# A change to a kernel

A Trainium2 kernel in Tile for eight cores. Each change is traced through the code before it is run; then its result is given, and at the end why.

## The inputs

From the reference program:

~~~python
D_MODEL = 1024
BATCH = 1
SEQ = 256
DEPTH = 2
SSM_WIDTH = D_MODEL // 2
SSM_GROUP = 16
SSM_GROUPS = SSM_WIDTH // SSM_GROUP
SSM_STATE = 64
DT_MIN = 1e-3
DT_MAX = 1e-1
N_Q_HEADS = 8
N_KV_HEADS = 2
HEAD_DIM = 64
GQA_GROUP = N_Q_HEADS // N_KV_HEADS
CMP_BLOCK = 32
CMP_STRIDE = 16
CMP_HIDDEN = 256
SEL_BLOCK = 64
N_SEL = 16
WINDOW = 512
Q_BLOCK = 128
ROPE_THETA = 10000.0
N_NSA_BRANCH = 3
D_FF = 2816
CONV_WIDTH = 3
RMS_EPS = 1e-6
NEG_INF = -1e30
FORCE_BONUS = 1e4
Q_WIDTH = N_Q_HEADS * HEAD_DIM
KV_WIDTH = N_KV_HEADS * HEAD_DIM
IN_SPLITS = (SSM_WIDTH, Q_WIDTH, KV_WIDTH, KV_WIDTH, KV_WIDTH, KV_WIDTH, KV_WIDTH, KV_WIDTH, N_Q_HEADS * N_NSA_BRANCH, D_MODEL, D_MODEL)
IN_WIDTH = sum(IN_SPLITS)
kernel_name = 'hybrid_s5_nsa_convffn'
~~~

The reference program's inputs, by name, type and shape, before any split over the cores:

~~~text
x: bfloat16 [1, 256, 1024]
norm_mix: bfloat16 [2, 1024]
w_in: bfloat16 [2, 1024, 3864]
ssm_a_re: bfloat16 [2, 32, 64]
ssm_a_im: bfloat16 [2, 32, 64]
ssm_log_dt: bfloat16 [2, 32]
ssm_b_re: bfloat16 [2, 32, 64, 16]
ssm_b_im: bfloat16 [2, 32, 64, 16]
ssm_c_re: bfloat16 [2, 32, 16, 64]
ssm_c_im: bfloat16 [2, 32, 16, 64]
ssm_d: bfloat16 [2, 512]
ssm_w_glu: bfloat16 [2, 512, 1024]
cmp_pe_k: bfloat16 [2, 32, 64]
cmp_w1_k: bfloat16 [2, 2048, 256]
cmp_b1_k: bfloat16 [2, 256]
cmp_w2_k: bfloat16 [2, 256, 64]
cmp_pe_v: bfloat16 [2, 32, 64]
cmp_w1_v: bfloat16 [2, 2048, 256]
cmp_b1_v: bfloat16 [2, 256]
cmp_w2_v: bfloat16 [2, 256, 64]
w_branch_ssm: bfloat16 [2, 512, 1024]
w_branch_nsa: bfloat16 [2, 512, 1024]
w_out: bfloat16 [2, 1024, 1024]
norm_ffn: bfloat16 [2, 1024]
w_ffn_in: bfloat16 [2, 1024, 5632]
ffn_conv_w: bfloat16 [2, 3, 2816]
ffn_conv_b: bfloat16 [2, 2816]
w_ffn_out: bfloat16 [2, 2816, 1024]
norm_final: bfloat16 [1024]
~~~

## The kernel

This version passes the check below. Parts that the changes do not touch are left out, as marked.

~~~python
import math
import numpy as np
import ml_dtypes
from concourse import mybir
import concourse.bass as bass
from concourse.kernels.custom_comms.mesh import tile_mesh_allgather_device, tile_mesh_alltoall_device
BF = mybir.dt.bfloat16
F32 = mybir.dt.float32
HF = mybir.dt.float16
ACT = mybir.ActivationFunctionType
ALU = mybir.AluOpType
AX = mybir.AxisListType
G8 = [list(range(8))]
NEG = -1e30
R8 = ("core_a", "core_b", "hbm")
R4 = ("core_b", "hbm")
MAGIC = 12582912.0
DEPTH = 1.6
DEPTH0 = 4.0
NWARM = 16
NWARM0 = 7
NWARM2 = 8
NWARM3 = 4
NWARM4 = 10
TWO_PI = 6.283185307179586
# ... lines 26 to 43 left out
def _consts():
    p = np.arange(128)
    ident = np.eye(128)
    R = np.zeros((128, 128))
# ... lines 48 to 67 left out
    cosT = np.tile(np.cos(ang).T, (4, 1))
    sinT = np.tile(np.sin(ang).T, (4, 1))
# ... lines 70 to 86 left out
    tt = np.tile(np.arange(256, dtype=np.float32)[None, :], (128, 1))
# ... lines 88 to 94 left out
def kernel(tc, ins, outs):
    nc = tc.nc
    out = outs[0]
    L = 2
    ET = mybir.EngineType
    c0n, cbn, off, crn, ctn, gmn = _consts()
    NCB = cbn.shape[1]
# ... lines 102 to 114 left out
    with tc.sbuf_pool(name="wp", bufs=1) as wp, tc.sbuf_pool(name="sp", bufs=1) as sp, \
# ... lines 116 to 118 left out
        def ps(shape=(128, 512), dt=F32, name="ps"):
            return pp.tile(list(shape), dt, name=name, tag="ps")
# ... lines 121 to 123 left out
        def dma(o, i, cost=0.8):
            d = nc.sync.dma_start(out=o, in_=i)
            while gates:
                tc.add_manual_dep(d.ins, gates.pop().ins.name,
                                  mybir.DependencyInfo(mybir.DependencyClass.Sync, mybir.DependencyReason.DATA), reason="gate")
            ahead = 0.0
            for prev, c in reversed(dmas):
                if ahead >= depth[0] - 0.01:
                    tc.add_manual_dep(d.ins, prev.ins.name,
# ... lines 133 to 137 left out
        def dma_s(o, i):
            return nc.sync.dma_start(out=o, in_=i)
        xin = sp.tile([32, 1024], BF, name="xin")
        dma(xin[:], ins["x"][0, bass.ds(pid * 32, 32), :], 0.2)
        c0 = wp.tile([128, 256], BF, name="c0")
        dma(c0[:], c0_d[:, :], 0.2)
        IDN, ONES = c0[:, 0:128], c0[:, 128:256]
        W = [dict() for _ in range(L)]
        for l in range(L):
            w = W[l]
            w["in"] = wp.tile([128, 8, 520], BF, name=f"win{l}")
            w["w1"] = wp.tile([128, 8, 256], BF, name=f"w1{l}")
            w["w2"] = wp.tile([128, 2, 2, 64], BF, name=f"w2{l}")
            w["g"] = wp.tile([128, 8, 256], BF, name=f"wg{l}")
        def win(l, kind):
            wi = ins["w_in"][l].rearrange("(k p) c -> p k c", p=128)
            t = W[l]["in"]
            o, off_, n = {"q": (0, pid * 64 + 512, 64), "kc": (64, kvh * 64 + 1024, 64), "ks": (128, kvh * 64 + 1280, 64),
                          "kw": (192, kvh * 64 + 1536, 64), "u": (256, pid * 64, 64), "vc": (320, kvh * 64 + 1152, 64),
                          "vs": (384, kvh * 64 + 1408, 64), "vw": (448, kvh * 64 + 1664, 64), "gt": (512, pid * 3 + 1792, 3)}[kind]
            dma(t[:, :, o:o + n], wi[:, :, bass.ds(off_, n)], 0.73 if n > 3 else 0.45)
        def load_w1(l, between=()):
            for kv, nme in enumerate("kv"):
                s = ins["cmp_w1_" + nme][l].rearrange("(s d) c -> d s c", d=64)
                dma(W[l]["w1"][64 * kv:64 * kv + 64], s, 0.73)
                if between:
                    between[kv]()
        def load_w2(l, only=None):
            for kv, nme in enumerate("kv"):
                if only not in (None, kv):
                    continue
                dma_s(W[l]["w2"][:, kv], ins["cmp_w2_" + nme][l].rearrange("(s h) d -> h s d", h=128))
        def load_g(l, ks=(0, 4)):
            wi = ins["w_in"][l].rearrange("(k p) c -> p k c", p=128)
            for kk in ks:
                dma(W[l]["g"][:, kk:kk + 4, :], wi[:, kk:kk + 4, bass.ds(pid * 256 + 1816, 256)], 0.73)
        def load_big(l, names, between=None):
            for nme, src, kt in (("glu", "ssm_w_glu", 4), ("bn", "w_branch_nsa", 4), ("bs", "w_branch_ssm", 4), ("out", "w_out", 8)):
                if nme not in names:
                    continue
                W[l][nme] = wp.tile([128, kt, 1024], BF, name=f"w{nme}{l}", tag=f"w{nme}")
                s = ins[src][l].rearrange("(k p) c -> p k c", p=128)
                for k in range(kt):
                    dma(W[l][nme][:, k:k + 1, :], s[:, k:k + 1, :])
                    if between:
                        between.pop(0)()
        def load_fi(l, abs_):
            if abs_[0] == 0:
                W[l]["fi"] = wp.tile([128, 8, 2, 352], BF, name=f"wfi{l}", tag="wfi")
            s = ins["w_ffn_in"][l].rearrange("(k p) c -> p k c", p=128)
            for ab in abs_:
                for kk in range(0, 8, 4):
                    dma(W[l]["fi"][:, kk:kk + 4, ab, :], s[:, kk:kk + 4, bass.ds(pid * 352 + 2816 * ab, 352)], 1.09)
        def load_fo(l, fs):
            if fs[0] == 0:
                W[l]["fo"] = wp.tile([128, 3, 1024], BF, name=f"wfo{l}", tag="wfo")
            s = ins["w_ffn_out"][l]
            for f in fs:
                n = 128 if f < 2 else 96
                dma(W[l]["fo"][0:n, f, :], s[128 * f:128 * f + n])
        rowsA = sp.tile([16, 128], BF, name="rowsA")
        rowsS = sp.tile([8, 128], BF, name="rowsS")
        ldt = sp.tile([4, 2], BF, name="ldt")
        rowsL = sp.tile([4, 2, 64], BF, name="rowsL")
        pe_n = sp.tile([8, L, 128], BF, name="pe_n")
        Bn = sp.tile([128, 2, L, 2, 16], BF, name="Bn")
        Cn = sp.tile([64, 2, L, 64], BF, name="Cn")
        rowsB = sp.tile([8, 128], BF, name="rowsB")
        rowsD = sp.tile([2, 64], BF, name="rowsD")
# ... lines 207 to 213 left out
        ctt = wp.tile([128, 258], F32, name="ctt")
        dma(ctt[:], ct_d[:, :], 0.4)
        win(0, "kc")
        cr = wp.tile([128, 512], HF, name="cr")
        COS, SIN = cr[:, 0:256], cr[:, 256:512]
        cb = wp.tile([128, NCB], BF, name="cb")
        C = {k: cb[:, a:b] for k, (a, b) in off.items()}
        NC1 = off["cmk"][1]
        gmask = wp.tile([128, 8], F32, name="gmask")
        rows3 = sp.tile([48, 128], BF, name="rows3")
        nc.vector.memset(rows3[:], 0.0)
        def small3(i):
# ... lines 226 to 229 left out
            elif i < 5:
                f = i - 2
                n = 128 if f < 2 else 96
                dma_s(rows3[24 + 6 * f:30 + 6 * f, 0:n], ins["ffn_conv_w"].rearrange("l j c -> (l j) c")[:, 128 * f:128 * f + n])
            else:
                f = i - 5
                n = 128 if f < 2 else 96
                dma_s(rows3[42 + 2 * f:44 + 2 * f, 0:n], ins["ffn_conv_b"][:, 128 * f:128 * f + n])
        def gate(inst):
            gates.append(inst)
        def load_group0():
            def dma_b(ri):
                dma_s(Bn[:, ri], ins["ssm_b_" + ("re", "im")[ri]].rearrange("l (t g) p h -> (g p) l t h", t=2))
            def dma_c(ri):
                dma_s(Cn[:, ri], ins["ssm_c_" + ("re", "im")[ri]].rearrange("l g h p -> (g h) l p"))
# ... lines 245 to 268 left out
        dm = sp.tile([128, 1], F32, name="dm")
        nc.vector.memset(dm[:], 1.0)
        dmo = sp.tile([128, 1], F32, name="dmo")
        epst = sp.tile([128, 1], F32, name="epst")
        nc.vector.memset(epst[:], 1e-6)
        halfpi = sp.tile([128, 1], F32, name="halfpi")
        nc.vector.memset(halfpi[:], math.pi / 2)
        one1 = sp.tile([1, 1], F32, name="one1")
        nc.vector.memset(one1[:], 1.0)
        zero = sp.tile([128, 256], BF, name="zero")
        nc.gpsimd.memset(zero[:], 0.0)
        cs_s, pcz, vcz, apad = [], [], [], []
        for l in range(L):
            for lst, shp, nme in ((cs_s, [128, 4, 16], "csend"), (pcz, [128, 2, 128], "pc"), (vcz, [128, 64], "vc"), (apad, [128, 3, 258], "apad")):
                t = sp.tile(shp, HF, name=f"{nme}{l}")
                nc.gpsimd.memset(t[:], 0.0)
                lst.append(t)
        def table(func):
            act(out=dmo[:], in_=dm[:], func=func)
        wps = pw.tile([128, 512], F32, name="wps")
        def warm(n):
            for _ in range(n):
                mm(wps[:, 0:256], lhsT=IDN, rhs=c0[:], start=True, stop=True)
        table(ACT.Sqrt)
        id16 = wp.tile([128, 128], HF, name="id16")
        nc.vector.tensor_copy(out=id16[:], in_=IDN)
        xT = rp.tile([128, 8, 32], F32, name="xT", tag="xT")
# ... lines 296 to 299 left out
        colA = wp.tile([128, 16], F32, name="colA")
# ... lines 301 to 303 left out
        class Rms:
            def __init__(self, gcol, name, dt=HF, rows=False):
                self.rows = rows
                self.gcol, self.name, self.dt = gcol, name, dt
                self.sq = [rp.tile([128, 4, 32], BF, name="sq", tag=f"sq{j}") for j in range(2)]
                self.xg = [rp.tile([128, 4, 32], dt if rows else F32, name="xg", tag=f"xg{j}") for j in range(2)]
                self.s = ps((32, 1) if rows else (128, 32))
            def part(self, k0, x):
                n = x.shape[1]
                self.pre(k0, x)
                self.acc(k0, n)
            def pre(self, k0, x):
                n = x.shape[1]
                j, o = k0 // 4, k0 % 4
                act(out=self.sq[j][:, o:o + n], in_=x, func=ACT.Square)
                tt_(out=self.xg[j][:, o:o + n], in0=x, in1=self.gcol[:, k0:k0 + n].unsqueeze(2).to_broadcast([128, n, 32]), op=ALU.mult)
            def acc(self, k0, n):
                for k in range(k0, k0 + n):
                    if self.rows:
                        mm(self.s[:], lhsT=self.sq[k // 4][:, k % 4, :], rhs=ONES[:, 0:1], start=k == 0, stop=k == 7)
                        continue
                    mm(self.s[:], lhsT=ONES, rhs=self.sq[k // 4][:, k % 4, :], start=k == 0, stop=k == 7)
            def finish(self, nwarm):
                warm(nwarm)
                rs = rp.tile([128, 32], F32, name="rs", tag="rs")
                act(out=rs[:], in_=self.s[:], func=ACT.Sqrt, scale=1.0 / 1024, bias=epst[:])
                nc.vector.reciprocal(out=rs[:], in_=rs[:])
                h = [sp.tile([128, 4, 32], self.dt, name=f"{self.name}{j}") for j in range(2)]
                for j in range(2):
                    self.last = tt_(out=h[j][:], in0=self.xg[j][:], in1=rs[:].unsqueeze(1).to_broadcast([128, 4, 32]), op=ALU.mult)
                return h
        def allgather_h(h, name):
            ha = [rp.tile([128, 4, 8, 32], HF, name=f"{name}{j}", tag=f"hT{j}") for j in range(2)]
            with tc.collective(replica_groups=G8, shared_outs=[ha[0][:], ha[1][:]], sems=2) as cc:
                incs = [cc.remote_dma_broadcast_einops(ha[j][:], h[j][:], remote_sem=cc.sems[j], repeat="R p k t -> S p k R t") for j in range(2)]
                for j in range(2):
                    cc.wait_inc(cc.sems[j], incs[j], acquire=[ha[j][:]])
            return lambda k: ha[k // 4][:, k % 4]
        rm = Rms(colA[:, 0:8], "h_m0")
        warm(4)
        for j in range(2):
            rm.part(4 * j, xT[:, 4 * j:4 * j + 4])
        cols2 = wp.tile([128, 12], F32, name="cols2")
        den = sp.tile([128, 4], F32, name="den")
        dtm = sp.tile([128, 4], F32, name="dtm")
        hm = rm.finish(8)
        hT = allgather_h(hm, "hT_m0")
        gate(rm.last)
        load_group0()
        nc.vector.tensor_copy(out=rowsL[:], in_=ldt[:].unsqueeze(2).to_broadcast([4, 2, 64]))
        pt2 = ps((128, 12), BF)
        nc.tensor.transpose(pt2[:, 0:8], rowsS[:], IDN[0:8, 0:8])
        nc.tensor.transpose(pt2[:, 8:12], rowsL[:].rearrange("a g p -> a (g p)"), IDN[0:4, 0:4])
        warm(NWARM0)
        nc.vector.tensor_copy(out=cols2[:], in_=pt2[:])
        table(ACT.Exp)
        sm = {}
        def S4(nme):
            if nme not in sm:
                sm[nme] = sp.tile([128, 4], F32, name="s4" + nme)
            return sm[nme][:]
# ... lines 365 to 378 left out
        SC = 6.2831845
# ... lines 380 to 383 left out
        BT, CT, DD = [None] * L, [None] * L, [None] * L
        def prep_tables(l):
            prep_tables_a(l, *prep_tables_d(l))
        def prep_tables_d(l):
            tb = wp.tile([128, 2, 3, 256], HF, name=f"tab{l}")
            ph = r1.tile([128, 2, 256], F32, name="ph", tag=f"ph{l}")
            pr = r1.tile([128, 2, 256], F32, name="pr", tag=f"pr{l}")
            for T in range(2):
                th = sm["th"][:, 2 * l + T:2 * l + T + 1]
                ts_(out=pr[:, T, :], in0=ctt[:, 0:256], scalar1=th, scalar2=MAGIC, op0=ALU.mult, op1=ALU.add)
            ts_(out=pr[:], in0=pr[:], scalar1=MAGIC, scalar2=None, op0=ALU.subtract)
            for T in range(2):
                th = sm["th"][:, 2 * l + T:2 * l + T + 1]
                stt_(out=ph[:, T, :], in0=ctt[:, 0:256], scalar=th, in1=pr[:, T, :], op0=ALU.mult, op1=ALU.subtract)
            return tb, ph, pr
        def prep_tables_a(l, tb, ph, pr):
            act(out=pr[:], in_=ph[:], func=ACT.Abs)
            act(out=tb[:, :, 1, :], in_=ph[:], func=ACT.Sin, scale=SC)
            act(out=tb[:, :, 0, :], in_=pr[:], func=ACT.Sin, scale=-SC, bias=halfpi[:])
            if l == 0:
                act(out=tb[:, :, 2, :], in_=ph[:], func=ACT.Sin, scale=-SC)
            tabs.append((tb[:, :, 0, :], tb[:, :, 1, :], tb[:, :, 2, :]))
        def prep_B(l, eng=nc.gpsimd):
            bb = rp.tile([128, 2, 2, 16], F32, name="bb", tag="bb")
            tmp = rp.tile([128, 2, 2, 16], F32, name="btmp", tag="btmp")
            blk = rp.tile([128, 2, 2, 64], HF, name="blk", tag="blk")
            bt = wp.tile([64, 2, 2, 128], HF, name=f"BT{l}")
# ... lines 411 to 423 left out
        def prep_B1(l, bb, blk, eng):
            for ri in range(2):
                eng.tensor_tensor(out=blk[:, :, ri, :].rearrange("p t (g h) -> p t g h", h=16),
                    in0=bb[:, ri].unsqueeze(2).to_broadcast([128, 2, 4, 16]),
                    in1=C["bm"].rearrange("p (t g h) -> p t g h", t=2, h=16), op=ALU.mult)
        def prep_B2(l, blk, bt):
            pt = ps((64, 4, 128), HF)
            for j in range(4):
                nc.tensor.transpose(pt[:, j, :], blk[:, j // 2, j % 2, :], id16[:])
            nc.vector.tensor_copy(out=bt[:].rearrange("p a b c -> p (a b) c"), in_=pt[:])
            BT[l] = bt
        def prep_colsD():
            pt = ps((64, 2), BF)
            nc.tensor.transpose(pt[:], rowsD[:], IDN[0:2, 0:2])
            nc.vector.tensor_copy(out=colsD[:], in_=pt[:])
        def prep_C(l):
            cblk = rp.tile([64, 2, 2, 128], BF, name="cblk", tag="cblk")
            for ri in range(2):
                for T in range(2):
                    stt_(out=cblk[:, T, ri, :].rearrange("p (g s) -> p g s", g=2),
                         in0=Cn[:, ri, l, :].unsqueeze(1).to_broadcast([64, 2, 64]), scalar=1.0 if ri == 0 else -1.0,
                         in1=C["cmk"].rearrange("p (t g s) -> p t g s", t=2, g=2)[0:64, T], op0=ALU.mult, op1=ALU.mult)
            dd = wp.tile([64, 64], BF, name=f"dd{l}")
            ts_(out=dd[:], in0=IDN[0:64, 0:64], scalar1=colsD[:, l:l + 1], scalar2=None, op0=ALU.mult)
            DD[l] = dd
            return cblk
        def prep_C2(l, cblk):
            ct_ = wp.tile([128, 2, 2, 64], BF, name=f"CT{l}")
            pt = ps((128, 4, 64), BF)
            for j in range(4):
                nc.tensor.transpose(pt[:, j, :], cblk[:, j // 2, j % 2, :], IDN[0:64, 0:64])
            nc.vector.tensor_copy(out=ct_[:].rearrange("p a b c -> p (a b) c"), in_=pt[:])
            CT[l] = ct_
        cols3 = wp.tile([128, 48], F32, name="cols3")
        colsB = wp.tile([128, 2, L, 2], F32, name="colsB")
        colsD = wp.tile([64, 2], F32, name="colsD")
        gid = wp.tile([128, 2, 128], HF, name="gid")
        def prep_small():
            pt = ps((128, 26), BF)
            nc.tensor.transpose(pt[:, 0:8], rowsB[:], IDN[0:8, 0:8])
            for l in range(L):
                nc.tensor.transpose(pt[:, 8 + 8 * l:16 + 8 * l], pe_n[:, l, :], IDN[0:8, 0:8])
            for l in range(L):
                peT = wp.tile([128, 8], F32, name=f"peT{l}")
                nc.vector.tensor_copy(out=peT[:], in_=pt[:, 8 + 8 * l:16 + 8 * l])
                W[l]["peT"] = peT
            nc.vector.tensor_copy(out=colsB[:].rearrange("p v l h -> p (v l h)"), in_=pt[:, 0:8])
        def prep_cols3():
            pt = ps((128, 48), BF)
            nc.tensor.transpose(pt[:], rows3[:], IDN[0:48, 0:48])
            nc.vector.tensor_copy(out=cols3[:], in_=pt[:])
        tq0 = prep_tables_d(0)
        gt_ = nc.gpsimd.tensor_tensor
        def coeffs():
            gt_(out=S4("abr"), in0=S4("mag"), in1=S4("cs"), op=ALU.mult)
            gt_(out=S4("abi"), in0=S4("mag"), in1=S4("sn"), op=ALU.mult)
            nc.gpsimd.tensor_scalar(out=S4("abr"), in0=S4("abr"), scalar1=1.0, scalar2=None, op0=ALU.subtract)
            gt_(out=S4("t3"), in0=S4("abr"), in1=lr, op=ALU.mult)
            gt_(out=S4("t4"), in0=S4("abi"), in1=li, op=ALU.mult)
            gt_(out=S4("t5"), in0=S4("abi"), in1=lr, op=ALU.mult)
            gt_(out=S4("t6"), in0=S4("abr"), in1=li, op=ALU.mult)
            gt_(out=S4("t3"), in0=S4("t3"), in1=S4("t4"), op=ALU.add)
            gt_(out=S4("t5"), in0=S4("t5"), in1=S4("t6"), op=ALU.subtract)
            gt_(out=S4("fr"), in0=S4("t3"), in1=den[:], op=ALU.mult)
            gt_(out=S4("fi"), in0=S4("t5"), in1=den[:], op=ALU.mult)
        coeffs()
        bx0 = prep_B(0, nc.vector)
        def projs(groups, hT, wt, rows=None):
            p = [ps((128, 256)) for _ in groups]
            def half(g, j):
                lo, hi = groups[g]
                for k in range(4 * j, 4 * j + 4):
                    mm(p[g][0:hi - lo, :], lhsT=wt[:, k, lo:hi], rhs=hT(k), start=k == 0, stop=k == 7)
            for g in range(len(groups)):
                half(g, 0)
            for g in range(len(groups)):
                half(g, 1)
            return p
        def proj(lo, hi, hT, wt):
            return projs([(lo, hi)], hT, wt)[0]
        for l in range(L):
# ... lines 505 to 509 left out
            uT = rp.tile([64, 256], HF, name="uT", tag="uT")
            act(out=uT[:], in_=pC[0:64, :], func=ACT.Copy)
            kvs = r1.tile([128, 15, 8], F32, name="kvs", tag="kvs")
            kvc = r1.tile([128, 15, 8], HF, name="kvc", tag="kvc")
            def mine(t):
                return t.rearrange("p (m e) -> p m e", e=8)[:, bass.ds(r4, 29), :][:, 0:29:2, :]
            act(out=kvs[64:128], in_=mine(pC[64:128, :]), func=ACT.Copy)
            pcA = rp.tile([128, 256], HF, name="rpc", tag="rpc")
            psA = rp.tile([128, 256], HF, name="rps", tag="rps")
            tt_(out=pcA[:], in0=pA[:], in1=COS, op=ALU.mult)
            tt_(out=psA[:], in0=pA[:], in1=SIN, op=ALU.mult)
            bs = [r1.tile([128, 2, 256], HF, name=f"bs{T}", tag=f"bs{T}") for T in range(2)]
            m1 = [r1.tile([128, 2, 256], HF, name=f"m1{T}", tag=f"m1{T}") for T in range(2)]
            m2 = [r1.tile([128, 2, 256], HF, name=f"m2{T}", tag=f"m2{T}") for T in range(2)]
            pcB = rp.tile([128, 256], HF, name="rpc", tag="rpc")
            psB = rp.tile([128, 256], HF, name="rps", tag="rps")
            def bproj(between=None):
                b_ = [ps((128, 2, 256)) for _ in range(2)]
                for T in range(2):
                    for ri in range(2):
                        mm(b_[T][:, ri, :], lhsT=BT[l][:, T, ri, :], rhs=uT[:], start=True, stop=True)
                act(out=bs[0][:], in_=b_[0][:], func=ACT.Copy)
                if between:
                    between()
                act(out=bs[1][:], in_=b_[1][:], func=ACT.Copy)
            def modulate(T, eng):
                t2_ = eng.tensor_tensor
                if T == 1:
# ... lines 538 to 542 left out
                    for o in ops[1:]:
                        tc.add_manual_dep(o.ins, sent[0].ins.name,
# ... lines 545 to 550 left out
            def addpe():
                nc.gpsimd.tensor_tensor(out=kvc[:], in0=kvs[:], in1=w["peT"][:].unsqueeze(1).to_broadcast([128, 15, 8]), op=ALU.add)
            def keyrope():
                qc = ps((128, 256))
                mm(qc[0:64, :], lhsT=C["SIk"], rhs=pcA[:], start=True, stop=False)
                mm(qc[0:64, :], lhsT=C["SRk"], rhs=psA[:], start=False, stop=True)
                act(out=kvs[0:64], in_=mine(qc[0:64, :]), func=ACT.Copy)
                if l > 0:
                    addpe()
            hid = rp.tile([128, 4, 16], HF, name="hid", tag="hid")
            h1 = rp.tile([128, 4, 16], F32, name="h1", tag="h1")
            h2 = rp.tile([128, 4, 16], F32, name="h2", tag="h2")
            h3 = rp.tile([128, 4, 16], F32, name="h3", tag="h3")
            csend = cs_s[l]
            crecv = sp.tile([128, 8, 4, 16], HF, name=f"crecv{l}")
            wv = [r1.tile([128, 2, 256], HF, name=f"wv{T}", tag=f"wv{T}") for T in range(2)]
            Q = r1.tile([128, 256], HF, name="Q", tag="Q")
            K = r1.tile([128, 256], HF, name="K", tag="K")
            def scan(T, ri):
                nc.vector.tensor_tensor_scan(out=wv[T][:, ri, :], data0=sm["mag"][:, 2 * l + T:2 * l + T + 1].to_broadcast([128, 256]),
                                             data1=m1[T][:, ri, :], initial=0.0, op0=ALU.mult, op1=ALU.add)
            def vproj(i):
                for k in range(8):
                    mm(vp[:, i, 0:131], lhsT=hT(k)[:, 4 * i:4 * i + 4, :].rearrange("p s t -> p (s t)"), rhs=wt[:, k, 384:515], start=k == 0, stop=k == 7)
            negm = [rp.tile([128, 1], F32, name=f"negm{j}", tag=f"negm{j}") for j in range(4)]
            negc = rp.tile([128, 2], F32, name="negc", tag="negc")
            sums = [rp.tile([128, 2], F32, name=f"sums{j}", tag=f"sums{j}") for j in range(2)]
            sumc = rp.tile([128, 2], F32, name="sumc", tag="sumc")
            P = [r1.tile([128, 384], HF, name=f"P{j}", tag=f"P{j}") for j in range(2)]
            V = r1.tile([128, 2, 128], HF, name="V", tag="V")
            gt = rp.tile([128, 2, 3], F32, name="gt", tag="gt")
            wts = [rp.tile([128, 2], F32, name=f"wts{j}", tag=f"wts{j}") for j in range(3)]
            gtc = rp.tile([128, 2], F32, name="gtc", tag="gtc")
            dg = [r1.tile([128, 2, 128], HF, name=f"dg{j}", tag=f"dg{j}") for j in range(3)]
            PT = [r1.tile([128, 384], HF, name=f"PT{j}", tag=f"PT{j}") for j in range(2)]
            PTc = r1.tile([128, 256], HF, name="PTc", tag="PTc")
            e1 = [r1.tile([128, 2, 256], HF, name=f"e1{j}", tag=f"e1{j}") for j in range(2)]
            e2 = [r1.tile([128, 2, 256], HF, name=f"e2{j}", tag=f"e2{j}") for j in range(2)]
            rng = ((0, 128), (128, 384))
            sent = []
            def compress():
# ... lines 592 to 597 left out
                if l == 0:
                    nc.vector.tensor_copy(out=csend[:, 0:2, 0:15], in_=hk[:, :, 0:15])
                else:
                    act(out=csend[:, 0:2, 0:15], in_=hk[:, :, 0:15], func=ACT.Copy)
                sent.append(nc.vector.tensor_copy(out=csend[:, 2:4, 0:15], in_=hv[:, :, 0:15]))
                tile_mesh_allgather_device(tc, crecv[:].rearrange("p r a n -> p r (a n)"), csend[:].rearrange("p a n -> p (a n)"), "R p f -> S p R f", replica_groups=G8)
            def hsum():
                hs = ps((128, 4, 16))
                for r in range(8):
                    mm(hs[:].rearrange("p a n -> p (a n)"), lhsT=gid[:, r // 4, :], rhs=crecv[:, r].rearrange("p a n -> p (a n)"), start=r == 0, stop=r == 7)
                b1 = colsB[:, :, l, :].unsqueeze(3).to_broadcast([128, 2, 2, 16])
                tt_(out=h1[:].rearrange("p (v h) n -> p v h n", v=2), in0=hs[:].rearrange("p (v h) n -> p v h n", v=2), in1=b1, op=ALU.add)
                tt_(out=h2[:], in0=h1[:], in1=h1[:], op=ALU.mult)
                stt_(out=h2[:], in0=h2[:], scalar=1.0 / 0.044715, in1=h1[:], op0=ALU.add, op1=ALU.mult)
                act(out=h3[:], in_=h2[:], func=ACT.Tanh, scale=0.7978845608028654 * 0.044715)
            def hidden():
                stt_(out=hid[:], in0=h3[:], scalar=1.0, in1=h1[:], op0=ALU.add, op1=ALU.mult)
            def qproj():
                qq = ps((128, 256))
                mm(qq[:], lhsT=C["SIq"], rhs=pcA[:], start=True, stop=False)
                mm(qq[:], lhsT=C["SRq"], rhs=psA[:], start=False, stop=True)
                act(out=Q[:], in_=qq[:], func=ACT.Copy, scale=0.125)
            def kproj():
                kk = ps((128, 256))
                mm(kk[:], lhsT=IDN, rhs=pcB[:], start=True, stop=False)
                mm(kk[:], lhsT=C["R"], rhs=psB[:], start=False, stop=True)
                act(out=K[:], in_=kk[:], func=ACT.Copy)
            def ropeB(pB):
                tt_(out=pcB[:], in0=pB[:], in1=COS, op=ALU.mult)
                tt_(out=psB[:], in0=pB[:], in1=SIN, op=ALU.mult)
            S = []
            def scores_mm():
                for b in range(2):
                    hs = slice(64 * b, 64 * b + 64)
                    s_ = ps((128, 384))
                    mm(s_[:], lhsT=IDN, rhs=C["mfull"], start=True, stop=False)
                    mm(s_[:, 0:128], lhsT=Q[hs, 0:128], rhs=K[hs, 0:128], start=False, stop=False)
                    mm(s_[:, 128:384], lhsT=Q[hs, 128:256], rhs=K[hs, 0:256], start=False, stop=True)
                    S.append(s_)
            def rowmaxes():
                for b in range(2):
                    for i in range(2):
                        a0, a1 = rng[i]
                        nc.vector.tensor_reduce(out=negm[2 * b + i][:], in_=S[b][:, a0:a1], axis=AX.X, op=ALU.max, negate=True)
            def expS(b):
                for i in range(2):
                    a0, a1 = rng[i]
                    act(out=P[b][:, a0:a1], in_=S[b][:, a0:a1], func=ACT.Exp, bias=negm[2 * b + i][:], accum_out=sums[b][:, i:i + 1])
            if l == 0:
# ... lines 647 to 671 left out
                scan(0, 1)
            else:
                bproj(keyrope)
                pB = proj(128, 256, hT, wt)
# ... lines 676 to 699 left out
            gsend = sp.tile([128, 8, 2, 32], HF, name=f"gsend{l}")
            pgs = []
            def pghalf(j, h):
                if h == 0:
                    pgs.append(ps((128, 256)))
                for k in range(4 * h, 4 * h + 4):
                    mm(pgs[j][:], lhsT=w["g"][:, k, 128 * j:128 * j + 128], rhs=hT(k), start=k == 0, stop=k == 7)
            def gtanh(j):
                act(out=gsend[:, :, j, :], in_=pgs[j][:].rearrange("p (s t) -> p s t", t=32), func=ACT.Tanh, scale=0.5)
# ... lines 709 to 721 left out
            kc = rp.tile([64, 16], HF, name="kc", tag="kc")
# ... lines 723 to 731 left out
            def diag(b):
                for i in range(2):
                    ts_(out=dg[b][:, i, :], in0=IDN, scalar1=wts[b][:, i:i + 1], scalar2=None, op0=ALU.mult)
            def ptrans(b):
                p_ = ps((128, 384))
                mm(p_[:, 0:128], lhsT=P[b][:, 0:128], rhs=dg[b][:, 0, :], start=True, stop=True)
                mm(p_[:, 128:256], lhsT=P[b][:, 128:256], rhs=dg[b][:, 1, :], start=True, stop=True)
                mm(p_[:, 256:384], lhsT=P[b][:, 256:384], rhs=dg[b][:, 1, :], start=True, stop=True)
                return p_
            def demod(T, eng):
                t2_ = eng.tensor_tensor
                if T == 0:
                    for ri in range(2):
                        t2_(out=e1[T][:, ri], in0=wv[T][:, ri], in1=ct[:, T, :], op=ALU.mult)
                else:
                    t2_(out=e1[T][:], in0=wv[T][:], in1=ct[:, T, :].unsqueeze(1).to_broadcast([128, 2, 256]), op=ALU.mult)
                t2_(out=e2[T][:, 0, :], in0=wv[T][:, 1, :], in1=nt[:, T, :], op=ALU.mult)
                t2_(out=e2[T][:, 1, :], in0=wv[T][:, 0, :], in1=st[:, T, :], op=ALU.mult)
# ... lines 750 to 772 left out
            nc.vector.tensor_copy(out=PT[0][:], in_=pt0[:])
            op = [ps((128, 128)) for _ in range(2)]
            yp = ps((64, 256))
            mm(yp[:], lhsT=DD[l][:], rhs=uT[:], start=True, stop=False)
            for T in range(2):
                for e in (e1, e2):
                    for ri in range(2):
                        mm(yp[:], lhsT=CT[l][:, T, ri, :], rhs=e[T][:, ri, :], start=False, stop=(T == 1 and ri == 1 and e is e2))
            pcT = ps((128, 256))
            for i in range(2):
                mm(pcT[:, 128 * i:128 * i + 128], lhsT=Pc[:, i, :], rhs=dg[2][:, i, :], start=True, stop=True)
            nc.vector.tensor_copy(out=PTc[:], in_=pcT[:])
            for i in range(2):
                for b in range(2):
                    vv = V[:, :, 64 * b:64 * b + 64]
                    if i == 0:
                        mm(op[i][64:128, :], lhsT=vv[:, 0], rhs=PT[b][:, 0:128], start=b == 0, stop=False)
                    else:
                        mm(op[i][64:128, :], lhsT=vv[:, 0], rhs=PT[b][:, 128:256], start=b == 0, stop=False)
                        mm(op[i][64:128, :], lhsT=vv[:, 1], rhs=PT[b][:, 256:384], start=False, stop=False)
            for i in range(2):
                mm(op[i][64:128, :], lhsT=vc[:], rhs=PTc[:, 128 * i:128 * i + 128], start=False, stop=True)
            if l > 0:
                pghalf(1, 0)
                pghalf(1, 1)
            snd = sp.tile([128, 8, 32], HF, name=f"snd{l}")
            act(out=snd[0:64].rearrange("p s t -> p (s t)"), in_=yp[:], func=ACT.Gelu_apprx_tanh)
            last = nc.vector.tensor_copy(out=snd[64:128, 0:4].rearrange("p s t -> p (s t)"), in_=op[0][64:128, :])
            act(out=snd[64:128, 4:8].rearrange("p s t -> p (s t)"), in_=op[1][64:128, :], func=ACT.Copy)
            rcv = sp.tile([128, 8, 32], HF, name=f"rcv{l}")
            tile_mesh_alltoall_device(tc, rcv[:], snd[:], replica_groups=G8)
            if l > 0:
                gtanh(0)
                gtanh(1)
            grecv = sp.tile([128, 8, 2, 32], HF, name=f"grecv{l}")
            tile_mesh_alltoall_device(tc, grecv[:].rearrange("p s g t -> p s (g t)"), gsend[:].rearrange("p s g t -> p s (g t)"), replica_groups=G8, stream="g")
            gate(last)
            load_fi(l, (0,))
            warm(NWARM3)
            if l == 0:
                prep_cols3()
            yk = rp.tile([128, 4, 32], HF, name="yk", tag="yk")
            ok = rp.tile([128, 4, 32], HF, name="ok", tag="ok")
            for hh in range(2):
                nc.vector.tensor_copy(out=yk[64 * hh:64 * hh + 64], in_=rcv[0:64, hh::2, :])
            for hh in range(2):
                act(out=ok[64 * hh:64 * hh + 64], in_=rcv[64:128, hh::2, :], func=ACT.Copy)
            z = ps((128, 8, 32))
            for m in (4, 5, 6, 7, 0, 1, 2, 3):
                for k in range(4):
                    mm(z[:, m, :], lhsT=w["glu"][:, k, 128 * m:128 * m + 128], rhs=yk[:, k, :], start=k == 0, stop=k == 3)
            yn = ps((128, 8, 32))
            for m in range(8):
                for k in range(4):
                    mm(yn[:, m, :], lhsT=w["bn"][:, k, 128 * m:128 * m + 128], rhs=ok[:, k, :], start=k == 0, stop=k == 3)
            zt = rp.tile([128, 4, 32], F32, name="zt", tag="zt")
            act(out=zt[:], in_=z[:, 4:8, :], func=ACT.Tanh, scale=0.5)
            table(ACT.Sqrt)
            zz = rp.tile([128, 4, 32], HF, name="zz", tag="zz")
            stt_(out=zz[:], in0=zt[:], scalar=1.0, in1=z[:, 0:4, :], op0=ALU.add, op1=ALU.mult)
            t2 = rp.tile([128, 8, 32], F32, name="t2", tag="t2")
            stt_(out=t2[:], in0=grecv[:, 4:8].rearrange("p s g t -> p (s g) t"), scalar=1.0, in1=yn[:], op0=ALU.add, op1=ALU.mult)
            xo = [ps((128, 4, 32)), ps((128, 4, 32))]
            for j in range(2):
                mm(xo[j][:].rearrange("p m t -> p (m t)"), lhsT=IDN, rhs=zero[:, 0:128], start=True, stop=False)
            t1 = rp.tile([128, 8, 32], F32, name="t1", tag="t1")
            mg = [rp.tile([128, 2, 32], HF, name="mg", tag=f"mg{q}") for q in range(4)]
            ysq = []
            for q in range(4):
                ys = ps((128, 2, 32))
                for m in range(2):
                    for k in range(4):
                        mm(ys[:, m, :], lhsT=w["bs"][:, k, 256 * q + 128 * m:256 * q + 128 * m + 128], rhs=zz[:, k, :], start=k == 0, stop=k == 3)
                ysq.append(ys)
            def t1q(q):
                stt_(out=t1[:, 2 * q:2 * q + 2], in0=grecv[:, q].rearrange("p g t -> p g t"), scalar=1.0, in1=ysq[q][:], op0=ALU.add, op1=ALU.mult)
            t1q(0)
            for q in range(4):
                if q < 3:
                    t1q(q + 1)
                tt_(out=mg[q][:], in0=t1[:, 2 * q:2 * q + 2], in1=t2[:, 2 * q:2 * q + 2], op=ALU.add)
            xT2 = rp.tile([128, 8, 32], F32, name="xT", tag="xT")
            rm = Rms(cols3[:, 8 * l:8 * l + 8], f"h_f{l}")
            for q in range(4):
                for j in range(2):
                    for k in (2 * q, 2 * q + 1):
                        for m in range(4):
                            mm(xo[j][:, m, :], lhsT=w["out"][:, k, 512 * j + 128 * m:512 * j + 128 * m + 128], rhs=mg[q][:, k % 2, :], start=False, stop=(k == 7 and m == 3))
            for j in range(2):
                sl = slice(4 * j, 4 * j + 4)
                stt_(out=xT2[:, sl], in0=xo[j][:], scalar=0.25, in1=xT[:, sl], op0=ALU.mult, op1=ALU.add)
            for j in range(2):
                rm.part(4 * j, xT2[:, 4 * j:4 * j + 4])
            xT = xT2
            load_fo(l, (0, 1))
            hf = rm.finish(NWARM)
            hT = allgather_h(hf, f"hT_f{l}")
            gate(rm.last)
            depth[0] = 2.4
            load_fi(l, (1,))
            load_fo(l, (2,))
            if l == 0:
                load_w1(1)
                load_w2(1)
                depth[0] = DEPTH
                for kd in ("u", "vc", "q", "kc", "ks", "kw"):
                    win(1, kd)
            table(ACT.Gelu_apprx_tanh)
            if l == 0:
                ts_(out=tabs[1][2], in0=tabs[1][1], scalar1=-1.0, scalar2=None, op0=ALU.mult)
                bx = prep_B(1)
                cx = prep_C(1)
            table(ACT.Gelu_apprx_tanh)
            ap_ = apad[l]
            cd = rp.tile([128, 3, 128], BF, name="cd", tag="cd")
            wc = 36 + 3 * l
            tt_(out=cd[:], in0=IDN.unsqueeze(1).to_broadcast([128, 3, 128]), in1=cols3[:, wc:wc + 3].unsqueeze(2).to_broadcast([128, 3, 128]), op=ALU.mult)
            def ffps(items):
                p = [ps((128, 256)) for _ in items]
                for j in range(2):
                    for g, (ab, f) in enumerate(items):
                        n = 128 if f < 2 else 96
                        for k in range(4 * j, 4 * j + 4):
                            mm(p[g][0:n, :], lhsT=w["fi"][:, k, ab, 128 * f:128 * f + n], rhs=hT(k), start=k == 0, stop=k == 7)
                return p
            pas = ffps([(0, 0), (0, 1)]) + ffps([(0, 2)])
            cv, hd = [], []
            ga = [r1.tile([128, 256], HF, name="ga", tag=f"ga{f}") for f in range(3)]
            for f in range(3):
                n = 128 if f < 2 else 96
                act(out=ap_[0:n, f, 2:258], in_=pas[f][0:n, :], func=ACT.Copy)
                wc = 24 + 6 * f + 3 * l
                if f == 2:
                    break
                c = r1.tile([128, 256], F32, name="cv", tag=f"cv{f}")
                ts_(out=c[0:n], in0=ap_[0:n, f, 2:258], scalar1=cols3[0:n, wc + 2:wc + 3], scalar2=cols3[0:n, 42 + 2 * f + l:43 + 2 * f + l], op0=ALU.mult, op1=ALU.add)
                for j in (1, 0):
                    stt_(out=c[0:n], in0=ap_[0:n, f, j:j + 256], scalar=cols3[0:n, wc + j:wc + j + 1], in1=c[0:n], op0=ALU.mult, op1=ALU.add)
                cv.append(c)
            for f in range(3):
                n = 128 if f < 2 else 96
                pb = ffps([(1, f)])[0]
                if f == 0:
                    pcv = ps((128, 256))
                    for j in range(3):
                        mm(pcv[0:96, :], lhsT=cd[0:96, j, 0:96], rhs=ap_[0:96, 2, j:j + 256], start=j == 0, stop=j == 2)
                    act(out=ga[0][:], in_=cv[0][:], func=ACT.Gelu_apprx_tanh)
                    act(out=ga[2][0:96], in_=pcv[0:96, :], func=ACT.Gelu_apprx_tanh, bias=cols3[0:96, 46 + l:47 + l])
                    act(out=ga[1][:], in_=cv[1][:], func=ACT.Gelu_apprx_tanh)
                h_ = r1.tile([128, 256], HF, name="hd", tag=f"hd{f}")
                tt_(out=h_[0:n], in0=ga[f][0:n], in1=pb[0:n, :], op=ALU.mult)
                hd.append(h_)
            xT2 = rp.tile([128, 8, 32], F32, name="xT", tag="xT")
            fsnd = [sp.tile([128, 8, 2, 32], HF, name=f"fsnd{l}{j}", tag=f"fsnd{j}") for j in range(4)]
            frcv = [sp.tile([128, 8, 2, 32], HF, name=f"frcv{l}{j}", tag=f"frcv{j}") for j in range(4)]
            def fout(p, m, fs):
                for f in fs:
                    n = 128 if f < 2 else 96
                    mm(p[:], lhsT=w["fo"][0:n, f, 128 * m:128 * m + 128], rhs=hd[f][0:n, :], start=f == 0, stop=f == 2)
            with tc.collective(replica_groups=G8, shared_outs=[t[:] for t in frcv], sems=4) as cc:
                incs = []
                po = [ps((128, 256)) for _ in range(4)]
                for m in range(4):
                    fout(po[m], m, (0, 1))
                for j in range(4):
                    for m in (2 * j, 2 * j + 1):
                        if m >= 4:
                            po.append(ps((128, 256)))
                        fout(po[m], m, (2,) if m < 4 else (0, 1, 2))
                    act(out=fsnd[j][:, :, 0, :], in_=po[2 * j][:].rearrange("p (s t) -> p s t", t=32), func=ACT.Copy)
                    last = nc.vector.tensor_copy(out=fsnd[j][:, :, 1, :], in_=po[2 * j + 1][:].rearrange("p (s t) -> p s t", t=32))
                    incs.append(cc.remote_dma_broadcast_einops(frcv[j][:].rearrange("p s m t -> p s (m t)"), fsnd[j][:].rearrange("p s m t -> p s (m t)"),
                                                               remote_sem=cc.sems[j], rearrange="R P S F -> S P R F"))
                for j in range(4):
                    cc.wait_inc(cc.sems[j], incs[j], acquire=[frcv[j][:]])
            table(ACT.Sqrt)
            if l == 0:
                gate(last)
                load_g(1, (0,))
                win(1, "vs")
                win(1, "vw")
                load_g(1, (4,))
            if l + 1 < L:
                rm = Rms(colA[:, 8:16], f"h_m{l + 1}")
            else:
                rm = Rms(cols3[:, 16:24], "h_fin", BF, True)
            fxs = [ps((128, 2, 32)) for _ in range(4)]
            ptf = []
            def rows(q):
                pt = ps((32, 2, 128), BF)
                for k in range(2):
                    nc.tensor.transpose(pt[:, k, :], rm.xg[q // 2][:, 2 * (q % 2) + k, :], IDN)
                ptf.append(pt)
            for j in range(4):
                fx = fxs[j]
                for r in range(8):
                    mm(fx[:], lhsT=IDN, rhs=frcv[j][:, r], start=r == 0, stop=r == 7)
                sl = slice(2 * j, 2 * j + 2)
                if j in (1, 2):
                    warm(2)
                tt_(out=xT2[:, sl], in0=fx[:], in1=xT[:, sl], op=ALU.add)
                if j > 0:
                    rm.pre(2 * j - 2, xT2[:, 2 * j - 2:2 * j])
            rm.pre(6, xT2[:, 6:8])
            if l + 1 == L:
                for q in range(3):
                    rows(q)
            warm(2)
            rm.acc(0, 8)
            xT = xT2
            if l + 1 < L:
                hm = rm.finish(9)
                prep_B2(1, *bx)
                prep_C2(1, cx)
                warm(7)
                hT = allgather_h(hm, f"hT_m{l + 1}")
                gate(rm.last)
                win(1, "gt")
                depth[0] = 2.4
                load_big(1, ("glu", "bn", "bs"))
                depth[0] = DEPTH
                load_big(1, ("out",))
                table(ACT.Exp)
        rsf = rp.tile([32, 1], F32, name="rsf", tag="rsf")
        act(out=rsf[:], in_=rm.s[:], func=ACT.Sqrt, scale=1.0 / 1024, bias=epst[0:32])
        rows(3)
        nc.vector.reciprocal(out=rsf[:], in_=rsf[:])
        osb = [sp.tile([32, 256], BF, name=f"osb{q}") for q in range(4)]
        oall = [wp.tile([32, 8, 256], BF, name=f"oall{q}", tag=("wout", "wglu", "wbn", "wbs")[q]) for q in range(4)]
        with tc.collective(replica_groups=G8, shared_outs=[t[:] for t in oall], sems=4) as cc:
            incs = []
            for q in range(4):
                pv_ = ptf[q][:].rearrange("p k c -> p (k c)")
                if q % 2:
                    ts_(out=osb[q][:], in0=pv_, scalar1=rsf[:], scalar2=None, op0=ALU.mult)
                else:
                    act(out=osb[q][:], in_=pv_, func=ACT.Copy, scale=rsf[:])
                incs.append(cc.remote_dma_broadcast_einops(oall[q][:], osb[q][:], remote_sem=cc.sems[q], repeat="R p f -> S p R f"))
            for q in range(4):
                cc.wait_inc(cc.sems[q], incs[q], acquire=[oall[q][:]])
        for q in range(4):
            (nc.sync if q % 2 == 0 else nc.scalar).dma_start(out=out[0].rearrange("(r p) c -> p r c", p=32)[:, :, 256 * q:256 * q + 256], in_=oall[q][:])
~~~

## The check

Each version is built for the chip and then run in the instruction-level simulator with its race detector on. The run must end, and the outputs must be finite and agree with the reference within bounds. A version can fail by a data race, a semaphore race, a deadlock, NaN or inf, wrong values, a read of memory that it has not written, or a refusal by the build. The simulator fills memory that was never written with NaN and refuses most reads of bytes that still belong to an earlier tile. Tile gives a tile its slot at its first write; tiles of one tag take their slots in the order in which the code first writes them, while other ready work may be reordered; a deadlock over slots is found when the kernel is built. The race detector takes semaphore waits and drains, with what follows from them, as order. Queue order serves between TensorE's matmuls and transposes, except in the row-tile case below; on another engine it does not order a compute instruction's write after an earlier compute instruction's read, whatever the distance. It also counts as data races, when nothing orders them, two engines on one PSUM bank and 32-partition quadrant, reads included; two matmuls from different row tiles of one tiling mode into one bank and quadrant; and two Pool instructions in which different Q7 cores both read or both write the same 16 partitions, the cores being counted from each operand's start partition. A wait on an engine's compute instruction covers its earlier compute instructions. Most reads of SBUF or PSUM bytes last written under another tensor's name are refused, padding included.

## Change 1, to the kernel above

~~~diff
--- before.py
+++ after.py
@@ -973,12 +973,14 @@
                 tt_(out=xT2[:, sl], in0=fx[:], in1=xT[:, sl], op=ALU.add)
                 if j > 0:
                     rm.pre(2 * j - 2, xT2[:, 2 * j - 2:2 * j])
+            rm.acc(0, 6)
             rm.pre(6, xT2[:, 6:8])
             if l + 1 == L:
-                for q in range(3):
-                    rows(q)
-            warm(2)
-            rm.acc(0, 8)
+                rows(0)
+                rows(1)
+            else:
+                warm(2)
+            rm.acc(6, 2)
             xT = xT2
             if l + 1 < L:
                 hm = rm.finish(9)
@@ -995,6 +997,7 @@
                 table(ACT.Exp)
         rsf = rp.tile([32, 1], F32, name="rsf", tag="rsf")
         act(out=rsf[:], in_=rm.s[:], func=ACT.Sqrt, scale=1.0 / 1024, bias=epst[0:32])
+        rows(2)
         rows(3)
         nc.vector.reciprocal(out=rsf[:], in_=rsf[:])
         osb = [sp.tile([32, 256], BF, name=f"osb{q}") for q in range(4)]
@@ -1003,7 +1006,7 @@
             incs = []
             for q in range(4):
                 pv_ = ptf[q][:].rearrange("p k c -> p (k c)")
-                if q % 2:
+                if q % 2 == 0:
                     ts_(out=osb[q][:], in0=pv_, scalar1=rsf[:], scalar2=None, op0=ALU.mult)
                 else:
                     act(out=osb[q][:], in_=pv_, func=ACT.Copy, scale=rsf[:])
~~~

### Trace

1. The hunks, in order.
 - Loop tail, added `rm.acc(0, 6)` ahead of `rm.pre(6, ...)`: six PE matmuls into `rm.s` (PSUM, tag "ps"), reading `sq0` and half of `sq1`.
 - Loop tail, `rows(2)` leaves the last layer's block. `rows(0)` and `rows(1)` stay. `warm(2)` (bank of `wps`) now runs only when l = 0.
 - Loop tail, `rm.acc(0, 8)` becomes `rm.acc(6, 2)`.
 - After the loop, `rows(2)` is added behind the Sqrt that writes `rsf` and ahead of `rows(3)`: one "ps" tile of (32, 2, 128) BF.
 - Output scaling: the test becomes `q % 2 == 0`, so DVE takes q = 0, 2 and ACT takes q = 1, 3. It touches `ptf`, `rsf` and `osb`.

2. Are the operands of `rm.acc(0, 6)` written? In the j loop, `if j > 0: rm.pre(2 * j - 2, ...)`. Trip j = 0 calls nothing. Trip j = 1 gives pre(0), trip 2 gives pre(2), trip 3 gives pre(4).
 - pre(0), with n = 2: j = 0, o = 0, writing `sq[0][:, 0:2]`.
 - pre(2): o = 2, writing `sq[0][:, 2:4]`.
 - pre(4): j = 1, o = 0, writing `sq[1][:, 0:2]`.
 - acc(0, 6) reads k = 0..3 in `sq[0]` and k = 4, 5 in `sq[1][:, 0:2]`.
 All of that is written earlier in the code, under the same tiles. pre(6) then writes `sq[1][:, 2:4]`, and acc(6, 2) reads k = 6, 7, which are those two columns. No unwritten column is read.

3. Is the sum still one complete group? In acc, `start=k == 0, stop=k == 7`. The first call issues k = 0 with start and 1..5 without. The second issues 6 and 7, with stop on 7. Each k occurs once, so the eight terms match the old acc(0, 8). `range(k0, k0 + n)` for (6, 2) gives 6, 7, and for (0, 6) gives 0..5.

4. Can something between the two halves disturb the open group? For l = 0, `warm(2)` writes `wps[:, 0:256]` with start=True. That tile is in the separate pool `pw` and is live throughout.
 For l = 1, `rows(0)` and `rows(1)` issue 2-byte transposes. The Trainium skill's PSUM page says that such a transpose clears the bits of its bank as `first_mm` does, so sharing a bank with `rm.s` would destroy the partial sum.
 However, PSUM tiles are padded to one bank, and `rm.s` holds its slot from k = 0 until the Sqrt has read it. The `pt` tiles are therefore in other banks, and clearing reaches one bank only. The suspicion closes on `pt = ps((32, 2, 128), BF)` being its own tile.

5. Slots of tag "ps". The buffer count is in a left-out line. There are 8 banks and `wps` takes one, so at most 7 are available.
 - Old order of first writes at the end: fx0, fx1, fx2, fx3, pt0, pt1, pt2, s, pt3.
 - New order: fx0, fx1, fx2, fx3, s, pt0, pt1, pt2, pt3.
 Could s at the fifth place wait for something that waits for s? With 7 slots, fx0..fx3, s, pt0 and pt1 fill them, and pt2 needs the slot of fx0. That is released after `tt_(out=xT2[:, sl], in0=fx[:], ...)` of j = 0, which depends only on fx0 and xT. pt3 likewise needs that of fx1.
 With fewer slots, s or pt0 would wait for fx0 or fx1, again released by adds ahead of them. At the end s, pt0..pt3 are live, five tiles. The old order reached the same five, since s was live with pt0..pt2 and pt3 was written before any pt was read in the code.

6. The same for l = 0. After fx3 comes s, then in `prep_B2(1, *bx)` and `prep_C2(1, cx)` one tile each. The first-write order is unchanged: no rows are there, so s already followed fx3. The s tile is read by the Sqrt in `rm.finish(9)`, which is before the prep tiles. No cycle arises.

7. Does acc(0, 6) ahead of pre(6) create an engine cycle? The PE matmul for k = 4 waits for ACT's Square of pre(4), which waits for DVE's add of j = 2. The matmuls for fx3 are earlier on PE. DVE's add of j = 3 needs only fx3, and pre(6) needs that add. Nothing ahead of acc(0, 6) waits for anything behind it.

8. Moved `rows(2)`. It reads `rm.xg[1][:, 0, :]` and `rm.xg[1][:, 1, :]`, by `q // 2 = 1` and `2 * (q % 2) + k`. pre(4) writes them through `tt_(out=self.xg[j][:, o:o + n], ...)`. With rows=True, xg has dtype BF, matching IDN and the BF PSUM output. The tile stays live, as `rows(3)` reads columns 2, 3 of it.
 The list order: appends 0, 1 in the loop, then 2, 3 after it, so `ptf[q]` still holds block q. The closure `rows` and its `rm` are those of l = 1, as `rm` is not rebound after the loop.

9. Does the Sqrt on ACT collide with `rows(2)` on PE? The Sqrt reads the bank of s while PE writes pt2's bank. They are different live tiles. If pt2 reuses an fx bank, its last reader is a DVE add, and Tile's slot release puts the order in a semaphore. Likewise s could go to no new tile before the Sqrt completes. No pair is left unordered.

10. Swapped engines. For q = 0, 2: `ts_(out=osb[q][:], in0=pv_, scalar1=rsf[:], ...)`. It takes one PSUM tensor input of [32, 256] bf16, a [32, 1] F32 scalar from SBUF, and an SBUF bf16 output. The VectorE page allows a pointer scalar, and the PSUM page allows PSUM reads of any dtype.
 For q = 1, 3: `act(..., func=ACT.Copy, scale=rsf[:])`, with the same shapes; the ScalarE page allows a per-partition scale pointer. Both compute pv · rsf.
 ACT's read of `rsf` comes from DVE's reciprocal, and DVE's read follows on its own engine. Tile tracks both as read-after-write and emits the waits. The reciprocal is still ahead of the scaling in the code.
 Each q has its own bank and its own `osb`, so ACT and DVE reading at the same time touch different banks.

11. The sends. `incs.append(cc.remote_dma_broadcast_einops(oall[q][:], osb[q][:], remote_sem=cc.sems[q], ...))` is unchanged: one semaphore per q, the same order of q, and the same wait loop. Only the producer of `osb[q]` changes, and the send follows it through the tile dependency. Four distinct semaphores leave no shared count.

12. Removed `warm(2)` for l = 1. Nothing reads `wps` for a result in the printed lines, so no wait or value goes with it. SBUF does not grow.

13. Weighing. No step leaves a fault. The riskiest new access is the group in `rm.s`, held open across the transposes of `rows(0)` and `rows(1)`. It closes on the separate one-bank tile and on `start=k == 0, stop=k == 7`. Second is the earlier slot of s, closed by the fx adds that free slots without needing s. The remaining uncertainty is the left-out buffer count and the scheduler's reordering. The forecast is that the version passes.

Verdict before the run: it passes the check (chance of passing: 94 in 100).

### Result

The version passed the check.

## Why change 1 passed

A near version read memory that it had not written, or went out of bounds:

~~~text
concourse.bass_interp.WorkerFailure: Worker process crashed during simulation: 1 (exit code 1), 2 (exit code 1), 3 (exit code 1), 4 (exit code 1), 5 (exit code 1), 7 (exit code 1), 8 (exit code 1)
Worker 1 raised RuntimeError: Attempt to read data for sbuf tensor sq_1196 (id: 198) accessed memory that's potentially conflicting with
- sq_201 (line 308, id: 48)
(The other workers' errors are in this exception's `raised`, and on stderr.)
~~~

From that version to this one:

~~~diff
--- before.py
+++ after.py
@@ -971,9 +971,8 @@
                 if j in (1, 2):
                     warm(2)
-                if j == 3:
-                    rm.acc(0, 6)
                 tt_(out=xT2[:, sl], in0=fx[:], in1=xT[:, sl], op=ALU.add)
                 if j > 0:
                     rm.pre(2 * j - 2, xT2[:, 2 * j - 2:2 * j])
+            rm.acc(0, 6)
             rm.pre(6, xT2[:, 6:8])
             if l + 1 == L:
~~~

The place most easily broken is the read of `sq[1][:, 0:2]` by the early half of the sum. `rm.acc(0, 6)` runs `for k in range(k0, k0 + n)`, so k = 4 and 5 read columns 0 and 1 of `sq[1]`. Only `rm.pre(4, ...)` writes these, and it is called on the trip j = 3 by `rm.pre(2 * j - 2, xT2[:, 2 * j - 2:2 * j])`. Here `rm.acc(0, 6)` stands after the loop, so pre(0), pre(2) and pre(4) have all been traced before it, and Tile makes the matmuls wait for the Squares.

The near version called it under `if j == 3:`, ahead of that trip's `rm.pre`. Only pre(0) and pre(2) had been traced, so k = 4 and 5 read a tile that the new `Rms` had not yet written. The message fits: it refuses a read of `sq_1196` because the bytes potentially conflict with `sq_201`, an earlier tile of that name. The message names no tag, but pre(0) and pre(2) had already filled all four columns of `sq[0]`, so the tile is the `sq1` one.

The rule comes from the check's statement and the message: most reads of bytes still belonging to an earlier tile are refused. The other half is safe likewise: `rm.pre(6, ...)` precedes `rm.acc(6, 2)`.

The trace in hindsight. The forecast was right, and step 2 decided it: it listed which `pre` call fills which columns of `sq` before `rm.acc(0, 6)` reads them, the very point the near version got wrong.

Step 5 overstates one count: the Sqrt, the last reader of s, stands ahead of `rows(3)` in both versions and ahead of `rows(2)` too in the new one, so in code order s and all four pt tiles are never needed at once, and at most four of the five are. Its orders of first writes are correct, and its conclusion does not turn on the count.

Step 5 rested on the left-out buffer count of tag "ps"; the pass settles that the build found no slot deadlock. Step 4's account of bank-wide clearing follows the PSUM page; the pass settles nothing about the chip there.

To carry over. When an accumulation is split and its first half moved earlier, list for each k the call that writes the operand's columns, and check that this call stands before the matmul in code order, including within the last loop trip.
